# A change to a kernel

A Trainium2 kernel in Tile for eight cores. Each change is traced through the code before it is run; then its result is given, and at the end why.

## The inputs

From the reference program:

~~~python
D_MODEL = 1024
BATCH = 1
SEQ = 2048
DEPTH = 1
CHUNK = 64
MIX_WIDTH = D_MODEL
ATTN_WIDTH = MIX_WIDTH // 2
SGU_WIDTH = MIX_WIDTH - ATTN_WIDTH
HEAD_DIM = 64
N_HEADS = ATTN_WIDTH // HEAD_DIM
KV_HEADS = 2
GQA_GROUP = N_HEADS // KV_HEADS
WINDOW = 128
WINDOW_CHUNKS = WINDOW // CHUNK
ROPE_THETA = 10000.0
SGU_BLOCK = 128
SGU_GROUPS = 4
SGU_GROUP_DIM = SGU_WIDTH // SGU_GROUPS
Q_DIM = N_HEADS * HEAD_DIM
KV_DIM = KV_HEADS * HEAD_DIM
IN_DIM = Q_DIM + 2 * KV_DIM + 2 * SGU_WIDTH
D_FF = int(math.ceil((8 * D_MODEL / 3) / 256) * 256)
NORM_EPS = 1e-6
NEG_INF = -1e30
kernel_name = "hymba_swa_sink_gmlp_sandwich_block"
_drawn_inputs = setup_float32
def setup_float32(seed: int = 0) -> dict:
    key = jax.random.key(0)
    ks = jax.random.split(key, 18)
    f32 = jnp.float32
    def gain(k, n):
        return 1.0 + 0.05 * jax.random.normal(k, (DEPTH, n), f32)
    return {
        "x": jax.random.normal(ks[0], (BATCH, SEQ, D_MODEL), f32),
        "norm_mix_pre": gain(ks[1], D_MODEL),
        "norm_mix_post": gain(ks[2], D_MODEL),
        "w_in": jax.random.normal(ks[3], (DEPTH, D_MODEL, IN_DIM), f32) * D_MODEL ** -0.5,
        "attn_sinks": 0.5 * jax.random.normal(ks[4], (DEPTH, N_HEADS), f32),
        "sgu_ln_g": gain(ks[5], SGU_WIDTH),
        "sgu_ln_b": 0.02 * jax.random.normal(ks[6], (DEPTH, SGU_WIDTH), f32),
        "sgu_w": jax.random.normal(ks[7], (DEPTH, SGU_GROUPS, SGU_BLOCK, SGU_BLOCK), f32) * SGU_BLOCK ** -0.5,
        "sgu_b": 1.0 + 0.1 * jax.random.normal(ks[8], (DEPTH, SGU_GROUPS, SGU_BLOCK), f32),
        "norm_out_attn": gain(ks[9], ATTN_WIDTH),
        "norm_out_sgu": gain(ks[10], SGU_WIDTH),
        "w_out": jax.random.normal(ks[11], (DEPTH, MIX_WIDTH, D_MODEL), f32) * MIX_WIDTH ** -0.5,
        "norm_ffn_pre": gain(ks[12], D_MODEL),
        "norm_ffn_post": gain(ks[13], D_MODEL),
        "w_gate": jax.random.normal(ks[14], (DEPTH, D_MODEL, D_FF), f32) * D_MODEL ** -0.5,
        "w_up": jax.random.normal(ks[15], (DEPTH, D_MODEL, D_FF), f32) * D_MODEL ** -0.5,
        "w_down": jax.random.normal(ks[16], (DEPTH, D_FF, D_MODEL), f32) * D_FF ** -0.5,
    }
def setup_float32(seed=0):
    import zlib
    import numpy as np
    out = dict(_drawn_inputs(seed))
    spreads = {}
    factors = {'attn_sinks': 8.0, 'sgu_ln_g': 3.015, 'sgu_ln_b': 7.019}
    for name, (base, spread) in spreads.items():
        noise = np.random.default_rng([zlib.crc32(name.encode()), seed]).standard_normal(out[name].shape)
        drawn = base * np.exp(spread * noise) if base else spread * noise
        out[name] = __import__('jax').numpy.asarray(drawn.astype(out[name].dtype))
    for name, factor in factors.items():
        out[name] = (out[name] * factor).astype(out[name].dtype)
    return out
def setup_inputs():
    return {k: jnp.asarray(v).astype(jnp.bfloat16) for k, v in setup_float32(0).items()}
~~~

## The kernel

This version passes the check below.

~~~python
import contextlib
import ml_dtypes
import numpy as np
import concourse.bass as bass
import concourse.tile as tile
from concourse import mybir
from concourse.masks import make_identity
from concourse.libnrt import (
    PhysicalAddress,
    get_dma_mask_from_physical,
    logical_to_physical_core_id,
)
BF = mybir.dt.bfloat16
F32 = mybir.dt.float32
AF = mybir.ActivationFunctionType
ALU = mybir.AluOpType
AX = mybir.AxisListType
D = 1024
FF = 2816
NFF = FF // 128
EPS = 1e-6
POOL = mybir.EngineType.Pool
SP = mybir.EngineType.SP
def input_shard_spec():
    return {"x": (None, ("core_a", "core_b", "hbm"), None)}
def _tables():
    pos = np.arange(2048).astype(np.float32)
    inv = (1.0 / (np.float32(10000.0) ** (np.arange(0, 64, 2, dtype=np.float32) / np.float32(64)))).astype(np.float32)
    ang = pos[:, None] * inv[None, :]
    c, s = np.cos(ang), np.sin(ang)
    mask = np.zeros((2048, 1), np.float32)
    mask[0:128] = -1e30
    return np.concatenate([c, -s, s, mask], axis=1).astype(ml_dtypes.bfloat16)
def kernel(tc, ins, outs):
    nc = tc.nc
    out = outs[0]
    x = ins["x"][0]
    def kview(name):
        return ins[name][0].rearrange("(k p) n -> p k n", p=128)
    w_in, w_out, w_gate, w_up, w_down = map(kview, ("w_in", "w_out", "w_gate", "w_up", "w_down"))
    tbl = nc.inline_tensor(_tables(), name="ropetbl")
    indt = nc.inline_tensor(np.kron(np.eye(4), np.ones((1, 128))).astype(ml_dtypes.bfloat16), name="indtbl")
    with contextlib.ExitStack() as es_:
        cp = es_.enter_context(tc.sbuf_pool(name="const", bufs=1))
        wp = es_.enter_context(tc.sbuf_pool(name="wring", bufs=10))
        ap_ = es_.enter_context(tc.sbuf_pool(name="acts", bufs=2))
        sm = es_.enter_context(tc.sbuf_pool(name="small", bufs=2))
        mmp = es_.enter_context(tc.psum_pool(name="mm", bufs=6))
        tpp = es_.enter_context(tc.psum_pool(name="tp", bufs=2))
        def mm():
            return mmp.tile([128, 512], F32, name="mm", tag="mm")
        at = mm
        def tp():
            return tpp.tile([128, 8, 128], BF, name="tp", tag="tp")
        es_.enter_context(tc.manual_schedule(engines={mybir.EngineType.PE, mybir.EngineType.Activation, POOL, mybir.EngineType.DVE}))
        ident = cp.tile([128, 128], BF, name="ident")
        gpre = cp.tile([8, 128], BF, name="gpre")
        nc.scalar.dma_start(gpre[:], ins["norm_mix_pre"][0].rearrange("(r c) -> r c", c=128))
        make_identity(nc, ident[:])
        prow = cp.tile([24, 128], BF, name="prow")
        for (nm, lo, n) in (("norm_ffn_pre", 0, 8), ("norm_out_attn", 8, 4), ("norm_out_sgu", 12, 4),
                            ("norm_ffn_post", 16, 8)):
            nc.gpsimd.dma_start(prow[lo:lo + n, :], ins[nm][0].rearrange("(r c) -> r c", c=128))
        sinkb = cp.tile([128, 8], BF, name="sinkb")
        nc.gpsimd.dma_start(sinkb[:], ins["attn_sinks"][0:1, :].to_broadcast([128, 8]))
        wq2 = [wp.tile([128, 4096], BF, name="w", tag="w") for _ in range(2)]
        wq4 = [w[:, 0:3072].rearrange("p (k n) -> p k n", n=768) for w in wq2]
        wqkv = [wq4[k // 4][:, k % 4, :] for k in range(8)]
        def qload(eng, k0, k1):
            eng.dma_start(wq4[k0 // 4][:, k0 % 4:k0 % 4 + k1 - k0, :], w_in[:, k0:k1, 0:768])
        xt = [ap_.tile([128, D], BF, name=f"x{t}", tag=f"x{t}", bufs=1) for t in range(2)]
        nc.sync.dma_start(xt[0][:], x[128:256, :])
        qload(nc.sync, 0, 1)
        qload(nc.sync, 1, 2)
        qload(nc.sync, 2, 4)
        nc.sync.dma_start(xt[1][:], x[0:128, :])
        qload(nc.sync, 4, 6)
        qload(nc.sync, 6, 8)
        pid = nc.sync.partition_id()
        cs2 = cp.tile([128, 2, 97], BF, name="cs2")
        nc.sync.dma_start(cs2[:], tbl[bass.ds(pid * 256, 256), :].rearrange("(t p) c -> p t c", p=128))
        cs = [cs2[:, 1, :], cs2[:, 0, :]]
        def wload(src, k0, k1, c0, c1, step=8):
            w = wp.tile([128, 4096], BF, name="w", tag="w")
            n = c1 - c0
            v = w[:, 0:(k1 - k0) * n].rearrange("p (k n) -> p k n", n=n)
            for k in range(k0, k1, step):
                e = min(k1, k + step)
                nc.sync.dma_start(v[:, k - k0:e - k0, :], src[:, k:e, c0:c1])
            return v
        def bload(name, n):
            t_ = cp.tile([128, n], BF, name=name + "_b")
            nc.sync.dma_start(t_[:], ins[name][0:1, :].to_broadcast([128, n]))
            return t_
        wv = wload(w_in, 0, 8, 1280, 1792, 4)
        sw = cp.tile([128, 4, 128], BF, name="sw")
        nc.sync.dma_start(sw[:], ins["sgu_w"][0].rearrange("g i j -> i g j"))
        wu = wload(w_in, 0, 8, 768, 1280, 2)
        lng = bload("sgu_ln_g", 512)
        bl = cp.tile([36, 128], BF, name="bl")
        br = cp.tile([36, 512], BF, name="br")
        ind = cp.tile([4, 512], BF, name="ind")
        lnb4 = cp.tile([4, 512], BF, name="lnb4")
        nc.gpsimd.memset(bl[:], 0.0)
        nc.gpsimd.memset(br[:], 0.0)
        nc.gpsimd.dma_start(bl[0:4, :], ins["sgu_b"][0])
        nc.gpsimd.dma_start(br[0:4, :], indt[:, :])
        nc.gpsimd.dma_start(ind[:], indt[:, :])
        nc.gpsimd.dma_start(lnb4[:], ins["sgu_ln_b"][0:1, :].to_broadcast([4, 512]))
        wo = [wload(w_out, 0, 4, 0, 1024, 1)]
        gpm = bload("norm_mix_post", D)
        wo.append(wload(w_out, 4, 8, 0, 1024, 1))
        mhalf = cp.tile([128, 1], F32, name="mhalf")
        nc.vector.memset(mhalf[:], -0.5)
        epst = cp.tile([128, 1], F32, name="epst")
        nc.vector.memset(epst[:], EPS)
        dummy = cp.tile([128, 1], F32, name="dummy")
        nc.scalar.activation(dummy[:], mhalf[:], AF.Exp)
        wz = cp.tile([128, 512], BF, name="wz")
        nc.vector.memset(wz[:], 0.0)
        def keep_warm(n):
            pz = mm()
            for i in range(n):
                nc.tensor.matmul(pz[:], wz[:, 0:128], wz[:], start=True, stop=True)
        keep_warm(5)
        ones64 = cp.tile([128, 64], BF, name="ones64")
        nc.gpsimd.memset(ones64[:], 1.0)
        def rstd_from(a, b=None, np_=128, keep=None):
            r = sm.tile([128, 1], F32, name="rstd", tag="rstd", bufs=12)
            ms = sm.tile([128, 1], F32, name="ms", tag="ms", bufs=8) if keep is None else keep
            nc.gpsimd.tensor_scalar(ms[0:np_], a, EPS, 1.0, ALU.add, ALU.mult)
            if b is not None:
                nc.gpsimd.tensor_scalar(ms[0:np_], b, ms[0:np_], 1.0, ALU.add, ALU.mult)
            nc.gpsimd.tensor_tensor(r[0:np_], ms[0:np_], mhalf[0:np_], ALU.pow)
            return r
        def meansq(in_, n, np_=128, total=None):
            junk = sm.tile([128, D], BF, name="junk", tag="junk", bufs=1)
            s = sm.tile([128, 1], F32, name="ssq", tag="ssq", bufs=8)
            nc.scalar.activation(junk[0:np_, 0:n], in_, AF.Square, scale=float((total or n) ** -0.5), accum_out=s[0:np_])
            return s
        xT = cp.tile([128, 8, 256], BF, name="xT")
        rs = [None, None]
        xms = [cp.tile([128, 1], F32, name=f"xms{t}") for t in range(2)]
        def xnorm(src, n, idx):
            rs[idx] = rstd_from(meansq(src[:], D, n)[0:n], None, n, xms[idx])
        def xT_scalar(p, off, ks):
            for k in ks:
                nc.scalar.activation(xT[:, k, off:off + 128], p[:, k, :], AF.Copy, scale=gx[:, k:k + 1])
        def xT_vector(p, off, n, a, b):
            nc.vector.tensor_tensor(xT[:, a:b, off:off + n], p[:, a:b, 0:n],
                                    gx[:, a:b].unsqueeze(2).to_broadcast([128, b - a, n]), ALU.mult)
        def xtrans(p, src, n, ks):
            for k in ks:
                nc.tensor.transpose(p[:, k, 0:n], src[0:n, k * 128:(k + 1) * 128], ident[0:n, 0:n])
        pq, pkv = [mm(), None], [mm(), mm()]
        def proj_q(t, k):
            nc.tensor.matmul(pq[t][:], xT[:, k, 128 * t:128 * t + 128], wqkv[k][:, 0:512], start=k == 0, stop=k == 7)
        def proj_kv(t, k):
            nc.tensor.matmul(pkv[t][:, 0:256], xT[:, k, 128 * t:128 * t + 128], wqkv[k][:, 512:768], start=k == 0, stop=k == 7)
        def qkv(t, ks):
            for k in ks:
                proj_kv(t, k)
                proj_q(t, k)
        def kv_b(ks):
            for k in ks:
                proj_kv(1, k)
        def q_b(ks):
            if pq[1] is None:
                pq[1] = mm()
            for k in ks:
                proj_q(1, k)
        kT = cp.tile([128, 320], BF, name="kT")
        hk = ap_.tile([128, 128], BF, name="hk", bufs=1)
        Vw = [cp.tile([128, 2, 65], BF, name=f"Vw{i}", tag=f"Vw{i}") for i in range(4)]
        qT = [None, None]
        mixT = [ap_.tile([128, 8, 128], BF, name="mixT") for _ in range(2)]
        hT = cp.tile([128, 8, 256], BF, name="hT")
        hff = cp.tile([128, NFF, 256], BF, name="hff")
        x2 = [None, None]
        rn = {}
        def rope(src, c, n, nh, m1, m2, eng=nc.vector, part=3):
            cosb = c[0:n, 0:32].unsqueeze(1).to_broadcast([n, 2 * nh, 32])
            nsin = c[0:n, 32:64].unsqueeze(1).to_broadcast([n, nh, 32])
            psin = c[0:n, 64:96].unsqueeze(1).to_broadcast([n, nh, 32])
            s4 = src.rearrange("p (h a d) -> p h a d", a=2, d=32)
            m4 = m2.rearrange("p (h a d) -> p h a d", a=2, d=32)
            if part & 1:
                eng.tensor_tensor(m4[:, :, 0, :], s4[:, :, 1, :], nsin, ALU.mult)
                eng.tensor_tensor(m4[:, :, 1, :], s4[:, :, 0, :], psin, ALU.mult)
            if part & 2:
                eng.tensor_tensor(m1.rearrange("p (h d) -> p h d", d=32), src.rearrange("p (h d) -> p h d", d=32), cosb, ALU.mult)
        def keys_b():
            hn = ap_.tile([128, 128], BF, name="hn", bufs=1)
            nc.scalar.activation(hn[:], pkv[1][:, 0:128], AF.Copy, scale=rs[1][:])
            hm1 = ap_.tile([128, 128], BF, name="hm1", tag="hm1", bufs=3)
            hm2 = ap_.tile([128, 128], BF, name="hm2", tag="hm2", bufs=3)
            rope(hn[:], cs[1], 128, 2, hm1[:], hm2[:], nc.gpsimd)
            nc.gpsimd.tensor_tensor(hk[:], hm1[:], hm2[:], ALU.add)
        def attn_chain(t):
            u = 1 - t
            nh = 10 if t == 0 else 8
            w = 64 * nh
            if t == 0:
                ka = ap_.tile([128, 128], BF, name="ka", bufs=1)
                hm1 = ap_.tile([128, 128], BF, name="hm1", tag="hm1", bufs=3)
                hm2 = ap_.tile([128, 128], BF, name="hm2", tag="hm2", bufs=3)
                rope(pkv[0][:, 0:128], csr[0], 128, 2, hm1[:], hm2[:])
                nc.vector.tensor_tensor(ka[:], hm1[:], hm2[:], ALU.add)
                keys_b()
                for i, kv in ((3, pkv[0]), (1, pkv[1])):
                    nc.scalar.activation(Vw[i][:, :, 0:64], kv[:, 128:256].rearrange("p (g d) -> p g d", d=64),
                                         AF.Copy, scale=rs[0 if i == 3 else 1][:])
            yield "evac"
            m1 = ap_.tile([128, 512], BF, name="m1", bufs=1)
            m2 = ap_.tile([128, 512], BF, name="m2", bufs=1)
            rope(pq[t][:], csr[t], 128, 8, m1[:], m2[:], part=1)
            yield "rope0"
            rope(pq[t][:], csr[t], 128, 8, m1[:], m2[:], part=2)
            yield "rope1"
            qr = ap_.tile([128, 4, 2, 64], BF, name="qr", bufs=1)
            nc.vector.tensor_tensor(qr[:].rearrange("p j g d -> p g j d"),
                                    m1[:].rearrange("p (g j d) -> p g j d", g=2, d=64),
                                    m2[:].rearrange("p (g j d) -> p g j d", g=2, d=64), ALU.add)
            if t == 0:
                nc.gpsimd.tensor_copy(Vw[2][64:128, :, 0:64], Vw[3][0:64, :, 0:64])
                nc.gpsimd.tensor_copy(Vw[2][0:64, :, 0:64], Vw[1][64:128, :, 0:64])
                nc.gpsimd.tensor_copy(Vw[0][64:128, :, 0:64], Vw[1][0:64, :, 0:64])
            yield "rope"
            if t == 0:
                ph = tp()
                nc.tensor.transpose(ph[:, 0, :], hk[:], ident[:])
                nc.tensor.transpose(ph[:, 1, :], ka[:], ident[:])
                nc.vector.tensor_copy(kT[:, 64:320], ph[:, 0:2, :].rearrange("p a b -> p (a b)"))
                yield "kT"
            p = tp()
            for j in range(4):
                nc.tensor.transpose(p[:, j, :], qr[:, j].rearrange("p g d -> p (g d)"), ident[:])
            yield "tq"
            q_ = ap_.tile([128, 4, 128], BF, name="qT")
            if t == 0:
                nc.vector.tensor_copy(q_[:], p[:, 0:4, :])
            else:
                nc.scalar.activation(q_[:], p[:, 0:4, :], AF.Copy)
            yield "qT"
            es = sm.tile([128, 8], F32, name="es")
            pss, nbs = [], []
            for g in range(2):
                ps = at()[:].rearrange("p (j k) -> p j k", j=4)
                for j in range(4):
                    for c in range(2):
                        nc.tensor.matmul(ps[64 * c:64 * c + 64, j, :],
                                         q_[64 * g:64 * g + 64, j, 64 * c:64 * c + 64],
                                         kT[64 * g:64 * g + 64, 128 * u + 64 * c:128 * u + 64 * c + 128],
                                         start=True, stop=True)
                pss.append(ps)
                yield f"score{g}"
            for g in range(2):
                mx = sm.tile([128, 4], F32, name="mx", bufs=4)
                nc.vector.tensor_reduce(mx[:], pss[g], AX.X, ALU.max)
                yield f"mx{g}"
                nb = sm.tile([128, 4], F32, name="nb", bufs=4)
                nc.vector.scalar_tensor_tensor(nb[:], mx[:], -0.125, nsink[:, 4 * g:4 * g + 4], ALU.mult, ALU.min)
                nc.gpsimd.tensor_tensor(es[:, 4 * g:4 * g + 4], nb[:], nsink[:, 4 * g:4 * g + 4], ALU.subtract)
                nbs.append(nb)
                yield f"max{g}"
            ptp = [tp(), tp()] if t else [tp()] * 2
            pT, pbs = [], []
            for g in range(2):
                pb = ap_.tile([128, 4, 128], BF, name="pb")
                for j in range(4):
                    nc.scalar.activation(pb[:, j, :], pss[g][:, j, :], AF.Exp, scale=0.125, bias=nbs[g][:, j:j + 1])
                if g == 1:
                    nc.scalar.activation(es[:], es[:], AF.Exp)
                pbs.append(pb)
                yield f"exp{g}"
            for g in range(2):
                for j in range(4):
                    nc.tensor.transpose(ptp[g][:, 4 * g + j, :], pbs[g][:, j, :], ident[:])
                yield f"tr{g}"
                pt_ = ap_.tile([128, 4, 128], BF, name="pT")
                nc.vector.tensor_copy(pt_[:], ptp[g][:, 4 * g:4 * g + 4, :])
                pT.append(pt_)
                yield f"pt{g}"
            a = ap_.tile([128, 512], BF, name="a", tag="a", bufs=4)
            pas = []
            for g in range(2):
                pa = at()[:, 0:260].rearrange("p (j d) -> p j d", d=65)
                for j in range(4):
                    for c in range(2):
                        nc.tensor.matmul(pa[64 * c:64 * c + 64, j, :], pT[g][:, j, 64 * c:64 * c + 64],
                                         Vw[2 * u + c][:, g, :], start=True, stop=True)
                pas.append(pa)
                yield f"pv{g}"
            def a_trans():
                p = tp()
                for k in range(4):
                    nc.tensor.transpose(p[:, k, :], a[:, 128 * k:128 * k + 128], ident[:])
                nc.vector.tensor_tensor(mixT[t][:, 0:4, :], p[:, 0:4, :], gfull[:, 8:12, :], ALU.mult)
                yield "aT"
            dens = [sm.tile([128, 4], F32, name="den", bufs=4) for _ in range(2)]
            for g in range(2):
                nc.vector.tensor_tensor(dens[g][:].unsqueeze(2), pas[g][:, :, 64:65], es[:, 4 * g:4 * g + 4].unsqueeze(2), ALU.add)
            for g in range(2):
                nc.vector.reciprocal(dens[g][:], dens[g][:])
            yield "den"
            for g in range(2):
                nc.vector.tensor_tensor(a[:, 256 * g:256 * g + 256].rearrange("p (j d) -> p j d", d=64), pas[g][:, :, 0:64],
                                        dens[g][:].unsqueeze(2).to_broadcast([128, 4, 64]), ALU.mult)
            yield "aw"
            if t == 0:
                yield from a_trans()
                rn["a"] = rstd_from(meansq(a[:], 512)[:])
                yield "anorm"
                return
            else:
                s_ = sm.tile([128, 1], F32, name="ssq", tag="ssq", bufs=8)
                nc.vector.scalar_tensor_tensor(junk2[:, 0:512], a[:], 1.0 / 512, a[:], ALU.mult, ALU.mult, accum_out=s_[:])
            r = rstd_from(s_[:])
            yield "anorm"
            nc.vector.tensor_scalar(a[:], a[:], r[:], None, ALU.mult)
            yield "asc"
            yield from a_trans()
        def sgu_chain(t):
            def proj(p, w, ks):
                for k in ks:
                    nc.tensor.matmul(p[:], xT[:, k, 128 * t:128 * t + 128], w[:, k, :], start=k == 0, stop=k == 7)
            pv = mm()
            for i in range(4):
                if t == 0 and i == 0:
                    proj(pv, wv, range(1))
                    yield "v"
                proj(pv, wv, range(1 if t == 0 and i == 0 else 2 * i, 2 * i + 2))
                yield f"v{i}"
            gv = ap_.tile([128, 512], BF, name="gv", tag="gv")
            def vgelu():
                nc.scalar.activation(gv[:], pv[:], AF.Gelu, scale=rs[t][:])
            def gstats():
                st = sm.tile([128, 6], F32, name="bst")
                nc.vector.bn_stats(st[:], gv[:])
                yield "bn"
                mv = sm.tile([128, 2], F32, name="mv")
                nc.vector.bn_aggr(mv[:], st[:])
                norm.extend([mv, rstd_from(mv[:, 1:2])])
                yield "gst"
            norm = []
            pu = mm()
            for i in range(4):
                proj(pu, wu, range(2 * i, 2 * i + 2))
                yield f"u{i}"
                if (t, i) in ((0, 1), (1, 3)):
                    vgelu()
                    yield "gv"
                    yield from gstats()
            gu = ap_.tile([128, 512], BF, name="gu", tag="a", bufs=4)
            nc.scalar.activation(gu[:], pu[:], AF.Gelu, scale=rs[t][:])
            yield "gu"
            mv, r = norm
            nc.vector.scalar_tensor_tensor(gv[:], gv[:], mv[:, 0:1], lng[:], ALU.subtract, ALU.mult)
            yield "ln"
            pg = at()
            nc.tensor.matmul(pg[:], bl[:], br[:], start=True, stop=False)
            yield "gb"
            swr = ap_.tile([128, 4, 128], BF, name="swr")
            nc.vector.tensor_scalar(swr[:], swT[:], r[:], None, ALU.mult)
            yield "lw"
            for g in range(4):
                nc.tensor.matmul(pg[:, 128 * g:128 * g + 128], swr[:, g, :], gv[:, 128 * g:128 * g + 128], start=False, stop=g == 3)
            yield "gate"
            s = ap_.tile([128, 512], BF, name="s")
            nc.vector.tensor_tensor(s[:], pg[:], gu[:], ALU.mult)
            yield "smul"
            def s_trans():
                p = tp()
                for k in range(4):
                    nc.tensor.transpose(p[:, k, :], s[:, 128 * k:128 * k + 128], ident[:])
                nc.vector.tensor_tensor(mixT[t][:, 4:8, :], p[:, 0:4, :], gfull[:, 12:16, :], ALU.mult)
                yield "sT"
            if t == 0:
                rn["s"] = rstd_from(meansq(s[:], 512)[:])
                yield "snorm"
                yield from s_trans()
                return
            r = rstd_from(meansq(s[:], 512)[:])
            yield "snorm"
            nc.vector.tensor_scalar(s[:], s[:], r[:], None, ALU.mult)
            yield "ssc"
            yield from s_trans()
        def post_stats(pm, n, gain):
            y = ap_.tile([128, 512], BF, name="y", bufs=3)
            nc.vector.tensor_tensor(y[:], pm[:], gain[:, 512 * n:512 * n + 512], ALU.mult)
            return meansq(pm[:], 512, total=D), y
        def post_apply(y, r, res, dst, n):
            sl = slice(512 * n, 512 * n + 512)
            nc.vector.scalar_tensor_tensor(dst[:, sl], y[:], r[:], res[:, sl], ALU.mult, ALU.add)
        def out_chain(t):
            pm = [mm(), mm()]
            def half(n, k0, k1, grp=8):
                for k in range(k0, k1):
                    nc.tensor.matmul(pm[n][:], mixT[t][:, k, :], wo[k // 4][:, k % 4, 512 * n:512 * n + 512],
                                     start=k % grp == 0, stop=k % grp == grp - 1)
            ss, ys, qs, crs = [], [], [], []
            def cross(n):
                cr = sm.tile([128, 1], F32, name="cr", bufs=4)
                nc.vector.scalar_tensor_tensor(junk2[:, 0:512], ys[n][:], 2.0 / D, xt[t][:, 512 * n:512 * n + 512],
                                               ALU.mult, ALU.mult, accum_out=cr[:])
                crs.append(cr)
            def stats(n):
                y = ap_.tile([128, 512], BF, name="y", bufs=3)
                nc.vector.tensor_tensor(y[:], pm[n][:], gpm[:, 512 * n:512 * n + 512], ALU.mult)
                ys.append(y)
                ss.append(meansq(pm[n][:], 512, total=D))
                if n:
                    cross(0)
                qs.append(meansq(y[:], 512, total=D))
            if t == 0:
                half(0, 0, 2, 4)
                yield "o00"
                half(0, 2, 4, 4)
                yield "o0x"
                ua_ = ap_.tile([128, D], F32, name="x2")
                def evac(n):
                    e = ua_[:, 512 * n:512 * n + 512]
                    nc.scalar.activation(e, pm[n][:], AF.Copy, scale=rn["a"][:])
                    return e
                ua = [evac(0)]
                yield "e0"
                half(1, 0, 2, 4)
                yield "o10"
                half(1, 2, 4, 4)
                yield "o12"
                ua.append(evac(1))
                yield "e1"
                pm = [mm(), mm()]
                def join(n):
                    u_ = ap_.tile([128, 512], BF, name="uj", tag=f"m{n + 1}", bufs=1)
                    nc.vector.scalar_tensor_tensor(u_[:], pm[n][:], rn["s"][:], ua[n], ALU.mult, ALU.add)
                    y = ap_.tile([128, 512], BF, name="y", bufs=3)
                    nc.vector.tensor_tensor(y[:], u_[:], gpm[:, 512 * n:512 * n + 512], ALU.mult)
                    ys.append(y)
                    ss.append(meansq(u_[:], 512, total=D))
                half(0, 4, 8, 4)
                join(0)
                qs.append(meansq(ys[0][:], 512, total=D))
                yield "o01"
                half(1, 4, 8, 4)
                yield "o11"
                join(1)
                cross(0)
                qs.append(meansq(ys[1][:], 512, total=D))
            else:
                half(0, 0, 4)
                yield "o00"
                half(1, 0, 4)
                yield "o10"
                half(0, 4, 8)
                s0, y = post_stats(pm[0], 0, gpm)
                ys.append(y)
                ss.append(s0)
                qs.append(meansq(y[:], 512, total=D))
                yield "o01"
                half(1, 4, 8)
                yield "o11"
                s0, y = post_stats(pm[1], 1, gpm)
                ys.append(y)
                ss.append(s0)
                cross(0)
                qs.append(meansq(y[:], 512, total=D))
            msy = sm.tile([128, 1], F32, name="msy")
            r = rstd_from(ss[0][:], ss[1][:], keep=msy)
            cross(1)
            yield "c1"
            qs = list(zip(qs, crs))
            ts = [sm.tile([128, 1], F32, name="xsum", bufs=4) for _ in range(2)]
            rr = sm.tile([128, 1], F32, name="rr")
            nc.vector.tensor_tensor(ts[1][:], qs[0][0][:], qs[1][0][:], ALU.add)
            nc.vector.reciprocal(rr[:], msy[:])
            nc.vector.tensor_tensor(ts[0][:], qs[0][1][:], qs[1][1][:], ALU.add)
            nc.vector.tensor_scalar(ts[1][:], ts[1][:], rr[:], xms[t][:], ALU.mult, ALU.add)
            yield "xs0"
            nc.vector.tensor_scalar(ts[0][:], ts[0][:], r[:], ts[1][:], ALU.mult, ALU.add)
            nc.vector.tensor_scalar(ts[1][:], ts[0][:], EPS, None, ALU.max)
            r2 = sm.tile([128, 1], F32, name="rstd", tag="rstd", bufs=12)
            nc.gpsimd.tensor_tensor(r2[:], ts[1][:], mhalf[:], ALU.pow)
            yield "xs"
            xx = ap_.tile([128, D], F32, name="x2")
            x2[t] = xx
            def resid():
                for n in range(2):
                    post_apply(ys[n], r, xt[t], xx, n)
                    yield f"x2{n}"
            if t == 1:
                yield from resid()
                h = ap_.tile([128, D], BF, name="h", tag="h")
                nc.scalar.activation(h[:, 704:1024], xx[:, 704:1024], AF.Copy, scale=r2[:])
                for (a_, b_) in ((0, 512), (512, 704)):
                    nc.vector.tensor_scalar(h[:, a_:b_], xx[:, a_:b_], r2[:], None, ALU.mult)
                yield "hs"
                for n in range(2):
                    p = tp()
                    for k in range(4 * n, 4 * n + 4):
                        nc.tensor.transpose(p[:, k, :], h[:, 128 * k:128 * k + 128], ident[:])
                    nc.vector.tensor_tensor(hT[:, 4 * n:4 * n + 4, 128 * t:128 * t + 128], p[:, 4 * n:4 * n + 4, :],
                                            gfull[:, 4 * n:4 * n + 4, :], ALU.mult)
                    yield f"h{n}"
            else:
                dg = [ap_.tile([128, 128], BF, name="dg", tag=f"dg{i}", bufs=1) for i in range(2)]
                nc.vector.tensor_scalar(dg[0][:], ident[:], r2[:], r[:], ALU.mult, ALU.mult)
                nc.vector.tensor_scalar(dg[1][:], ident[:], r2[:], None, ALU.mult)
                yield "hs"
                for n in range(2):
                    for k in (0, 2):
                        p = mm()[:, 0:256].rearrange("p (k t) -> p k t", k=2)
                        for i in range(2):
                            f0 = 128 * (k + i)
                            nc.tensor.matmul(p[:, i, :], ys[n][:, f0:f0 + 128], dg[0][:], start=True, stop=False)
                            nc.tensor.matmul(p[:, i, :], xt[t][:, 512 * n + f0:512 * n + f0 + 128], dg[1][:], start=False, stop=True)
                        nc.vector.tensor_tensor(hT[:, 4 * n + k:4 * n + k + 2, 0:128], p,
                                                gfull[:, 4 * n + k:4 * n + k + 2, :], ALU.mult)
                    yield f"h{n}"
                yield from resid()
        rx = cp.tile([128, 14336], BF, name="rx")
        rxs = [rx[:, 3584 * n:3584 * n + 3584].rearrange("p (r f) -> p r f", f=512) for n in range(2)]
        rh = [rx[:, 7168 + 1792 * i:7168 + 1792 * i + 1792].rearrange("p (r f) -> p r f", f=256) for i in range(4)]
        rxs += rh[0:2] + [rh[2 + h][64 * u:64 * u + 64] for h in range(2) for u in range(2)]
        halo = cp.tile([128, 192], BF, name="halo")
        cc = es_.enter_context(tc.collective(replica_groups=[list(range(8))], shared_outs=[rx[:], halo[:]], sems=10))
        def cores(arm):
            node = arm.logical - arm.logical % 8
            phys = [logical_to_physical_core_id(node % 128 + i, arm.node_id_4, trn_type="TRN2") for i in range(8)]
            return arm.logical % 8, phys
        def halo_send():
            vs = ap_.tile([64, 128], BF, name="vs", bufs=1)
            nc.gpsimd.tensor_copy(vs[:].rearrange("p (g d) -> p g d", d=64), Vw[3][64:128, :, 0:64])
            for arm in tc.SwitchCoreId([POOL], n=512):
                rank, phys = cores(arm)
                to = phys[(rank + 1) % 8]
                pa = PhysicalAddress.from_phys(to)
                for (dst, src, i) in ((halo[:, 0:64], kT[:, 256:320], 8), (halo[0:64, 64:192], vs[:], 9)):
                    cc.remote_dma(dst, src, remote_sem=cc.sems[i], pid=pa.pnc, routing_id=arm.pa.rid,
                                  dma_engine_mask=get_dma_mask_from_physical(arm.pa.phys, to))
        def halo_wait(i, part):
            for arm in tc.SwitchCoreId([POOL], n=512):
                rank, phys = cores(arm)
                mask = get_dma_mask_from_physical(phys[(rank - 1) % 8], phys[rank])
                cc.wait_inc(cc.sems[i], bin(mask).count("1"), acquire=[part])
        def halo_k():
            halo_wait(8, halo[:, 0:64])
            nc.gpsimd.tensor_scalar(kT[:, 0:64], halo[:, 0:64], mrest[:], None, ALU.mult)
            nc.gpsimd.tensor_tensor(kT[:, 0:64], kT[:, 0:64], kown[:], ALU.add)
        def halo_v():
            halo_wait(9, halo[0:64, 64:192])
            nc.gpsimd.tensor_scalar(Vw[0][0:64, :, 0:64], halo[0:64, 64:192].rearrange("p (g d) -> p g d", d=64),
                                    mrest[0:64], None, ALU.mult)
        pgt = mm()[:].bitcast(BF).rearrange("p (a b) -> p a b", b=128)
        nc.tensor.transpose(pgt[:, 0, 0:8], gpre[:], ident[0:8, 0:8])
        gx = cp.tile([128, 8], F32, name="gx")
        nc.vector.tensor_copy(gx[:], pgt[:, 0, 0:8])
        px = [tp(), tp()]
        xtrans(px[0], xt[0], 128, range(4))
        xtrans(px[1], xt[0], 128, range(4, 8))
        for a_ in (0, 2):
            xT_vector(px[0], 0, 128, a_, a_ + 2)
        xT_scalar(px[1], 0, range(4, 8))
        xnorm(xt[0], 128, 0)
        keep_warm(2)
        qkv(0, range(4))
        px = [tp(), tp()]
        xtrans(px[0], xt[1], 128, range(4))
        xtrans(px[1], xt[1], 128, range(4, 8))
        junk2 = sm.tile([128, D], BF, name="junk2", bufs=1)
        sqb = sm.tile([128, 1], F32, name="ssq", tag="ssq", bufs=8)
        nc.vector.scalar_tensor_tensor(junk2[:], xt[1][:], 1.0 / D, xt[1][:], ALU.mult, ALU.mult, accum_out=sqb[:])
        rs[1] = rstd_from(sqb[:], keep=xms[1])
        xT_vector(px[0], 128, 128, 0, 4)
        xT_scalar(px[1], 128, range(4, 8))
        csr = []
        def rope_scale(t):
            c = ap_.tile([128, 96], F32, name="csr", bufs=1, tag=f"csr{t}")
            nc.gpsimd.tensor_scalar(c[:], cs[t][:, 0:96], rs[t][:], 1.0, ALU.mult, ALU.mult)
            csr.append(c)
        rope_scale(0)
        qkv(0, range(4, 6))
        kv_b(range(6))
        for k in (6, 7):
            proj_kv(0, k)
        kv_b(range(6, 8))
        for k in (6, 7):
            proj_q(0, k)
        A, B = attn_chain(0), attn_chain(1)
        SA, SB = sgu_chain(0), sgu_chain(1)
        OA, OB = out_chain(0), out_chain(1)
        def go(ch, *names):
            for name in names:
                got = next(ch)
                assert got == name, (got, name)
        go(A, "evac")
        nsink = cp.tile([128, 8], F32, name="nsink")
        nc.gpsimd.tensor_scalar(nsink[:], sinkb[:], -1.0, None, ALU.mult)
        mcol = cp.tile([128, 1], F32, name="mcol")
        nc.gpsimd.tensor_copy(mcol[:], cs2[:, 0, 96:97])
        mfirst = cp.tile([128, 1], F32, name="mfirst")
        nc.gpsimd.tensor_scalar(mfirst[:], mcol[:], -1.0, None, ALU.is_lt)
        mrest = cp.tile([128, 1], F32, name="mrest")
        nc.gpsimd.tensor_scalar(mrest[:], mfirst[:], -1.0, 1.0, ALU.mult, ALU.add)
        rope_scale(1)
        for i in range(4):
            nc.gpsimd.memset(Vw[i][:, :, 64:65], 1.0)
        nc.gpsimd.tensor_copy(Vw[0][0:64, :, 64:65], mrest[0:64].unsqueeze(2).to_broadcast([64, 2, 1]))
        oh = cp.tile([128, 4, 36], BF, name="oh")
        nc.gpsimd.memset(oh[:], 0.0)
        for g in range(4):
            nc.gpsimd.memset(oh[:, g, 32 + g:33 + g], 1.0)
        swT = cp.tile([128, 4, 128], BF, name="swT")
        nc.gpsimd.memset(swT[64:128, :, 0:64], 0.0)
        go(A, "rope0", "rope1", "rope")
        q_b(range(6))
        go(A, "kT")
        q_b(range(6, 7))
        go(A, "tq", "qT")
        q_b(range(7, 8))
        go(SA, "v")
        pgt2 = mm()[:].bitcast(BF).rearrange("p (a b) -> p a b", b=128)
        nc.tensor.transpose(pgt2[:, 0, 0:24], prow[:], ident[0:24, 0:24])
        gcol = cp.tile([128, 24], BF, name="gcol")
        gfull = cp.tile([128, 16, 128], BF, name="gfull")
        def spread(a_):
            nc.gpsimd.tensor_copy(gfull[:, a_:a_ + 4, :], gcol[:, a_:a_ + 4].unsqueeze(2).to_broadcast([128, 4, 128]))
        halo_send()
        go(A, "score0", "score1", "mx0", "max0", "mx1", "max1")
        nc.vector.tensor_copy(gcol[:], pgt2[:, 0, 0:24])
        for a_ in (8, 12, 0, 4):
            spread(a_)
        go(A, "exp0", "exp1")
        swp = tp()
        for g in range(4):
            nc.tensor.transpose(swp[:, g, :], sw[:, g, :], ident[:])
        nc.vector.tensor_copy(swT[:, :, 64:128], swp[:, 0:4, 64:128])
        nc.vector.tensor_copy(swT[0:64, :, 0:64], swp[0:64, 0:4, 0:64])
        go(B, "evac", "rope0")
        go(SA, "v0", "v1", "v2", "v3")
        go(A, "tr0", "pt0")
        prs = mm()
        for g in range(4):
            nc.tensor.matmul(prs[0:36, 0:128], oh[:, g, :], swT[:, g, :], start=g == 0, stop=g == 3)
        go(SA, "u0")
        go(B, "rope1")
        go(A, "tr1", "pt1")
        nc.vector.tensor_copy(bl[32:36, :], prs[32:36, 0:128])
        go(B, "rope")
        go(SA, "u1", "gv")
        nc.gpsimd.tensor_tensor(br[32:36, :], lnb4[:], ind[:], ALU.mult)
        kown = ap_.tile([128, 64], BF, name="kown", bufs=1)
        nc.gpsimd.tensor_scalar(kown[:], kT[:, 64:128], mfirst[:], None, ALU.mult)
        go(A, "pv0", "pv1", "den", "aw")
        halo_k()
        go(SA, "bn", "gst", "u2")
        go(B, "tq", "qT")
        go(SA, "u3")
        go(A, "aT", "anorm")
        go(SA, "gu", "ln")
        nc.scalar.activation(dummy[:], mhalf[:], AF.Exp)
        halo_v()
        go(SA, "gb", "lw")
        go(B, "score0", "score1")
        go(OA, "o00")
        go(SA, "gate")
        go(OA, "o0x", "e0")
        go(B, "mx0")
        go(SA, "smul", "snorm")
        go(B, "max0")
        go(OA, "o10")
        go(SA, "sT")
        go(B, "mx1", "max1", "exp0")
        go(OA, "o12", "e1", "o01", "o11")
        go(OA, "c1")
        go(B, "exp1")
        go(SB, "v0", "v1", "v2", "v3", "u0", "u1", "u2", "u3")
        go(OA, "xs0", "xs")
        go(B, "tr0")
        nc.scalar.activation(dummy[:], mhalf[:], AF.Gelu)
        go(SB, "gv")
        go(OA, "hs")
        go(B, "pt0", "tr1", "pt1")
        go(OA, "h0", "h1")
        go(SB, "bn", "gst")
        go(B, "pv0", "pv1", "den", "aw")
        go(SB, "gu")
        nc.scalar.activation(dummy[:], mhalf[:], AF.Silu)
        flip = [0]
        def ffn(j, wg, wu_, jj, lo, hi):
            flip[0] += 1
            p = at() if flip[0] % 3 else mm()
            n = hi - lo
            pg, pu = p[:, 0:n], p[:, 256:256 + n]
            for (pp, w) in ((pg, wg), (pu, wu_)):
                for k in range(8):
                    nc.tensor.matmul(pp, w[:, k, 128 * jj:128 * jj + 128], hT[:, k, lo:hi], start=k == 0, stop=k == 7)
            s = ap_.tile([128, 256], BF, name="silu", bufs=3)
            nc.scalar.activation(s[:, 0:n], pg, AF.Silu)
            nc.vector.tensor_tensor(hff[:, j, lo:hi], pu, s[:, 0:n], ALU.mult)
        wd, wgu = [], []
        hook = {0: ((SB, "ln"),), 1: ((SB, "gb"), (SB, "lw"), (B, "anorm")), 2: ((SB, "gate"), (SB, "smul"), (SB, "snorm")), 3: ((B, "asc"),),
                4: ((OA, "x20"),), 5: ((B, "aT"), (SB, "ssc")), 6: ((SB, "sT"), (OB, "o00"), (OA, "x21")),
                7: ((OB, "o10"), (OB, "o01"), (OB, "o11"), (OB, "c1")), 8: ((OB, "xs0"), (OB, "xs")), 9: ((OB, "x20"),), 10: ((OB, "x21"),),
                11: ((OB, "hs"),), 13: ((OB, "h0"),), 14: ((OB, "h1"),)}
        for ch in range(6):
            c0, c1 = 512 * ch, min(FF, 512 * ch + 512)
            st = 2 if ch == 0 else 8
            wgu.append((wload(w_gate, 0, 8, c0, c1, st), wload(w_up, 0, 8, c0, c1, st)))
            if ch == 0:
                gpf = bload("norm_ffn_post", D)
            if ch == 3:
                for (lo, hi) in ((0, 128), (128, 256)):
                    for j in range(16):
                        ffn(j, *wgu[j // 4], j % 4, lo, hi)
                        if lo == 0:
                            for (chain, nm) in hook.get(j, ()):
                                go(chain, nm)
            elif ch > 3:
                for jj in range((c1 - c0) // 128):
                    ffn(4 * ch + jj, *wgu[ch], jj, 0, 256)
        for i in range(6):
            wd.append(wload(w_down, 4 * i, min(NFF, 4 * i + 4), 0, 1024))
        x2g = []
        for c in range(2):
            g_ = cp.tile([128, 512], F32, name=f"x2g{c}", tag=f"x2g{c}")
            nc.sync.dma_start(g_[:], x2[1][64 * c:64 * c + 64, :])
            x2g.append(g_)
        ova = out[0].rearrange("(r t p) (n f) -> t n p r f", t=2, p=128, n=2)
        ovb = out[0].rearrange("(r t c q) (n h f) -> t c h q n r f", t=2, c=2, q=64, n=2, h=2)
        ones4 = ones64[:, 0:4]
        gt = gcol[:, 16:24].rearrange("p (n i) -> p i n", n=2)
        if True:
            def ship(pieces):
                for arm in tc.SwitchCoreId([POOL, SP], n=512):
                    rank, phys = cores(arm)
                    for (i, src, store) in pieces:
                        sem = cc.sems[i]
                        if rank:
                            pa = PhysicalAddress.from_phys(phys[0])
                            cc.remote_dma(rxs[i][:, rank - 1, :], src, remote_sem=sem,
                                          pid=pa.pnc, routing_id=arm.pa.rid,
                                          dma_engine_mask=get_dma_mask_from_physical(arm.pa.phys, phys[0]))
                        else:
                            if i == 0:
                                cc.wait_entry_barrier(synchronizes=[rx[:]])
                            inc = sum(bin(get_dma_mask_from_physical(phys[q], phys[0])).count("1") for q in range(1, 8))
                            store(nc.gpsimd, 0, 1, src.unsqueeze(1))
                            cc.wait_inc(sem, inc, acquire=[rxs[i]])
                            store(nc.sync, 1, 8, rxs[i])
            def store_a(n):
                def st(eng, r0, r1, src):
                    eng.dma_start(ova[1, n][:, r0:r1, :], src)
                return st
            def store_b(c, h, p0, p1):
                def st(eng, r0, r1, src):
                    eng.dma_start(ovb[0, c, h].rearrange("q n r f -> (q n) r f")[p0:p1, r0:r1, :], src)
                return st
            nc.scalar.activation(dummy[:], epst[:], AF.Sqrt)
            sy = []
            for n in range(2):
                pd = mm()
                for j in range(NFF):
                    nc.tensor.matmul(pd[:], hff[:, j, 0:128], wd[j // 4][:, j % 4, 512 * n:512 * n + 512],
                                     start=j == 0, stop=j == NFF - 1)
                sy.append(post_stats(pd, n, gpf))
            ra = rstd_from(sy[0][0][:], sy[1][0][:])
            late = []
            for c in range(2):
                q0, q1 = 64 * c, 64 * c + 64
                pss, yt = mm(), tp()
                oc = ap_.tile([128, 512], BF, name="oc", tag="gv")
                def post(c, i, sq, y, pss, yt, oc):
                    for n in range(2):
                        nc.tensor.matmul(pss[:, 0:4], sq[:, n].rearrange("p t u -> p (t u)"), ones4,
                                         start=i == 0 and n == 0, stop=i == 3 and n == 1)
                    nc.tensor.transpose(yt[:, i, :], y[:].rearrange("p t n -> p (t n)"), ident[:])
                    if i < 3:
                        return
                    ms = sm.tile([128, 1], F32, name="ms", tag="ms", bufs=8)
                    nc.scalar.activation(ms[:], pss[:, 0:1], AF.Sqrt, bias=epst[:])
                    r = sm.tile([128, 1], F32, name="rstd", tag="rstd", bufs=12)
                    nc.vector.reciprocal(r[:], ms[:])
                    yf = yt[:].rearrange("p a b -> p (a b)")
                    for h in range(2):
                        sl = slice(256 * h, 256 * h + 256)
                        nc.vector.scalar_tensor_tensor(oc[:, sl], yf[:, sl], r[:], x2g[c][:, sl], ALU.mult, ALU.add)
                    cut = ((0, 128),) if c == 0 else ((0, 64), (64, 128))
                    ship([(2 + 2 * c + len(cut) * h + u, oc[p0:p1, 256 * h:256 * h + 256], store_b(c, h, p0, p1))
                          for h in range(2) for u, (p0, p1) in enumerate(cut)])
                for i in range(4):
                    last = c == 1 and i == 3
                    sq = ap_.tile([128, 2, 64, 2], BF, name="sq", tag="silu", bufs=3)
                    y = ap_.tile([128, 64, 2], BF, name="yT", tag="hm2", bufs=3)
                    for (d0, d1) in (((0, 1), (1, 2)) if last else ((0, 2),)):
                        nd = d1 - d0
                        pd = mm()[:, 0:64 * nd].rearrange("p (d t) -> p d t", d=nd)
                        for d in range(d0, d1):
                            for j in range(NFF):
                                m0 = 128 * i + 512 * d
                                nc.tensor.matmul(pd[:, d - d0, :], wd[j // 4][:, j % 4, m0:m0 + 128],
                                                 hff[:, j, 128 + q0:128 + q1], start=j == 0, stop=j == NFF - 1)
                        nc.scalar.activation(sq[:, d0:d1], pd.unsqueeze(3).to_broadcast([128, nd, 64, 2]), AF.Square, scale=1.0 / 32.0)
                        nc.vector.tensor_tensor(y[:, :, d0:d1].rearrange("p t n -> p n t"), pd,
                                                gt[:, i, d0:d1].unsqueeze(2).to_broadcast([128, nd, 64]), ALU.mult)
                    if c == 0 and i == 0:
                        o = ap_.tile([128, D], BF, name="o", tag="h")
                        for n in range(2):
                            post_apply(sy[n][1], ra, x2[0], o, n)
                        ship([(n, o[:, 512 * n:512 * n + 512], store_a(n)) for n in range(2)])
                    late.append((c, i, sq, y, pss, yt, oc))
                    while len(late) > (2 if c == 0 else 1):
                        post(*late.pop(0))
            post(*late.pop(0))
~~~

## The check

Each version is built for the chip and then run in the instruction-level simulator with its race detector on. The run must end, and the outputs must be finite and agree with the reference within bounds. A version can fail by a data race, a semaphore race, a deadlock, NaN or inf, wrong values, a read of memory that it has not written, or a refusal by the build. The simulator fills memory that was never written with NaN and refuses most reads of bytes that still belong to an earlier tile. Tile gives a tile its slot at its first write; tiles of one tag take their slots in the order in which the code first writes them, while other ready work may be reordered; a deadlock over slots is found when the kernel is built.

## Change 1, to the kernel above

~~~diff
--- before.py
+++ after.py
@@ -798,8 +798,8 @@
                         for d in range(d0, d1):
                             for j in range(NFF):
                                 m0 = 128 * i + 512 * d
-                                nc.tensor.matmul(pd[:, d - d0, :], wd[j // 4][:, j % 4, m0:m0 + 128],
-                                                 hff[:, j, 128 + q0:128 + q1], start=j == 0, stop=j == NFF - 1)
+                                nc.tensor.matmul(pd[:, d - d0, 0:64 - 16 * c], wd[j // 4][:, j % 4, m0:m0 + 128],
+                                                 hff[:, j, 128 + q0:128 + q1 - 16 * c], start=j == 0, stop=j == NFF - 1)
                         nc.scalar.activation(sq[:, d0:d1], pd.unsqueeze(3).to_broadcast([128, nd, 64, 2]), AF.Square, scale=1.0 / 32.0)
                         nc.vector.tensor_tensor(y[:, :, d0:d1].rearrange("p t n -> p n t"), pd,
                                                 gt[:, i, d0:d1].unsqueeze(2).to_broadcast([128, nd, 64]), ALU.mult)
~~~

### Trace

1. The diff has one hunk, inside the second-tile down projection. The matmul output shrinks from `pd[:, d - d0, :]` to `pd[:, d - d0, 0:64 - 16 * c]`. The moving operand shrinks from `hff[:, j, 128 + q0:128 + q1]` to `hff[:, j, 128 + q0:128 + q1 - 16 * c]`. It touches the PSUM tag "mm" (six one-bank slots) and reads of `hff`. No semaphore, pool or SBUF tile is altered.

2. Shapes for c = 0: `64 - 0` gives output columns 0:64, and the moving operand is `hff[:, j, 128:192]`, 64 columns. Nothing changes on this trip, for i = 0 to 3 and d = 0, 1.

3. Shapes for c = 1: q0 = 64, q1 = 128. The output is columns 0:48 and the moving operand is `hff[:, j, 192:240]`, 48 columns. Sizes agree, the output is 128 partitions by 48 fp32 within one bank, and the operands are bf16 in SBUF. The matmul is legal, so the build has no ground here.

4. Which bytes of `pd` are written when c = 1? For i = 0..2, nd = 2 and `pd = mm()[:, 0:128]` viewed as [128, 2, 64]. Matmuls write elements 0:48 (d = 0) and 64:112 (d = 1). Elements 48:64 and 112:128 get no write from this tile. For i = 3 the loop splits, nd = 1 for each half, and elements 48:64 of each of two tiles stay unwritten.

5. Who reads those elements? `nc.scalar.activation(sq[:, d0:d1], pd.unsqueeze(3).to_broadcast([128, nd, 64, 2]), AF.Square, scale=1.0 / 32.0)` reads all 64 columns per d. `nc.vector.tensor_tensor(y[:, :, d0:d1]..., pd, ...)` also reads all of `pd`. Both reads cover the 16 columns that no matmul of this tile wrote.

6. Could another writer fill them? `start=j == 0` gives first_mm; the Trainium skill's PSUM page says it clears has_written bits over the bank and quadrants but not data, and that bytes the matmul does not write keep their old data. So no zero arrives in columns 48:64. `mm()` gives a fresh tile with no memset, and no other line writes this `pd`. The unwritten elements belong to whichever earlier "mm" tile held that slot.

7. What do those bytes hold? The "mm" tag rotates over six slots. Earlier tiles include `pz` from `keep_warm`, the projections, the FFN pairs `p` and the c = 0 `pd` tiles. Each FFN pair with n = 256 writes all 512 columns, so the slots were physically written long before. At c = 1, i = 0, the preceding allocations are the four c = 0 `pd` tiles, the two `pss` and the two `sy` tiles; columns 48:64 of the slot still carry an earlier tile's bytes. The stated check refuses most reads of bytes that still belong to an earlier tile, so the read in step 5 is met there rather than NaN.

8. Would the read come out as NaN instead? That needs never-written bank bytes. All six slots have been written by full-width tiles, such as `pq` and the FFN's `p`, so finite stale data is what sits there. The ownership refusal comes before any value is formed.

9. Would wrong values be met first? If the read went through, tokens 48..63 of c = 1 would be garbage: `sq` feeds `pss` through `ones4`, `yt` takes the transpose of `y`, and `oc` is shipped. That is finite and wrong for token rows 240..255 of each core's 256. It lies downstream of the refused read, so it ranks second.

10. Order of accesses: does a shortened write create a race? The ScalarE and VectorE reads depend on the matmuls through the tile `pd`, whose bank-level tracking covers the same tile; the slot's previous accessors are released before the first matmul writes. The unwritten columns add no new unordered writer. The race suspicion closes on Tile's release before slot reuse.

11. Deadlock: the number of `mm()` calls and first writes stays the same; each `pd` still has a first write (j = 0, d = d0). The post queue `late` and the `ship` sequence are untouched, so semaphore counts on `cc.sems` hold.

12. Weighing: the certain fault is the ScalarE Square at c = 1, i = 0, reading `pd` columns 48:64 and 112:128, which its own tile never wrote and which still carry an earlier tile's data. It is met on every schedule and on every core; the matching VectorE multiply reads the same bytes. Wrong values for 16 tokens would follow only if the read were allowed. Forecast: a read of memory that this tile never wrote.

Verdict before the run: it reads memory that it has not written, or goes out of bounds (chance of passing: 2 in 100).

### Result

The version read memory that it had not written, or went out of bounds.

~~~text
concourse.bass_interp.WorkerFailure: Worker process crashed during simulation: 1 (exit code 1), 2 (exit code 1), 3 (exit code 1), 4 (exit code 1), 5 (exit code 1), 6 (exit code 1), 7 (exit code 1), 8 (exit code 1)
Worker 1 raised RuntimeError: Attempt to read data for psum tensor mm_5349 (id: 99) accessed memory that's potentially conflicting with
- mm_3758 (line 51, id: 90)
(The other workers' errors are in this exception's `raised`, and on stderr.)
~~~

## Trying a fix

Steps 5, 7 and 12 found it: `mm_5349` is likely the c = 1 `pd` whose last 16 columns per d no matmul wrote, on bytes still of `mm_3758`. A repair must compute those 16 tokens, beside the kept 48-column matmuls; a memset would ship wrong rows.

~~~diff
--- before.py
+++ after.py
@@ -801,4 +801,7 @@
                                 nc.tensor.matmul(pd[:, d - d0, 0:64 - 16 * c], wd[j // 4][:, j % 4, m0:m0 + 128],
                                                  hff[:, j, 128 + q0:128 + q1 - 16 * c], start=j == 0, stop=j == NFF - 1)
+                            for j in range(NFF * c):
+                                nc.tensor.matmul(pd[:, d - d0, 48:64], wd[j // 4][:, j % 4, m0:m0 + 128],
+                                                 hff[:, j, 240:256], start=j == 0, stop=j == NFF - 1)
                         nc.scalar.activation(sq[:, d0:d1], pd.unsqueeze(3).to_broadcast([128, nd, 64, 2]), AF.Square, scale=1.0 / 32.0)
                         nc.vector.tensor_tensor(y[:, :, d0:d1].rearrange("p t n -> p n t"), pd,
~~~

For c = 1 every d now gets columns 0:48 and then 48:64, the latter from `hff` columns 240:256, so both readers find all 64 written and correct. The new risk is a second accumulation group in one bank: its start clears bits, not data, and the 48-column group has already finished, as happens already between d = 0 and d = 1. For c = 0 the added loop is empty. No tile or semaphore count changes, so the risk is small. Chance of passing: 96 in 100.

The patched version passed the check.

The pass confirms that giving the last 16 columns their own matmuls closes the refused read and yields right values in the simulator; the patched version was not run on a chip. It cures the fault and keeps the 48-column matmuls. It gives up any saving in work: at c = 1 each 64-column matmul becomes one of 48 and one of 16, 176 extra in all. The code shows no other place to mend.

## Why change 1 failed

The rule given with the check decides it: most reads of bytes that still belong to an earlier tile are refused, the Square's here among them, and stale data in a reused slot does not count as this tile's own. Before the change, each d's matmuls covered all 64 columns that the Square and the multiply by `gt` read.

A chip raises no such refusal, but it would be harmed: the Trainium skill's PSUM page says unwritten bytes keep old data, so tokens 48 to 63 of the c = 1 half would be computed from stale values (not run).

The trace in hindsight. The forecast was right. Steps 4 and 5 decided it, and they hold.

Step 7 is false in "the preceding allocations are the four c = 0 `pd` tiles, the two `pss` and the two `sy` tiles". `sy` holds the results of `post_stats`, not PSUM tiles; the "mm" tiles meant are the two tile-0 `pd`. Also, `while len(late) > (2 if c == 0 else 1)` delays the first matmuls into the c = 1 `pss` until after the c = 1, i = 0 `pd` is written, so by first write only one `pss` precedes it.

The result bears out step 8: refusal, not NaN. Step 9's "token rows 240..255" is false: `hff` columns 128:256 belong to tile 1, which is loaded from `x[0:128, :]` and stored through `ovb[0, c, h]`, so the rows harmed would be 112..127 of each core's 256.

To carry over. When a change narrows a matmul's output slice in a reused PSUM tile, compare the columns written with the columns each evacuating instruction reads; the start flag clears bits, not data.
